# A change to a kernel

A Trainium2 kernel in raw Bass. Each change is traced through the code before it is run; then its result is given, and at the end why.

## The inputs

From the reference program:

~~~python
D_MODEL = 1024
BATCH = 1
SEQ = 256
DEPTH = 2
CHUNK = 64
N_A_LAYERS = DEPTH // 2
N_B_LAYERS = DEPTH - N_A_LAYERS
N_DENSE_LAYERS = (DEPTH + 1) // 2
N_MOE_LAYERS = DEPTH // 2
A_HEADS = 8
A_HEAD_DIM = D_MODEL // A_HEADS
A_WIDTH = A_HEADS * A_HEAD_DIM
A_CONV = 4
A_IN_COLS = 4 * A_WIDTH + 2 * A_HEADS
B_Q_HEADS = 16
B_KV_HEADS = 4
B_HEAD_DIM = 64
B_GROUP = B_Q_HEADS // B_KV_HEADS
WINDOW = 128
WINDOW_CHUNKS = WINDOW // CHUNK
BAND = (WINDOW_CHUNKS + 1) * CHUNK
REL_BUCKETS = 32
REL_MAX_DIST = 128
D_FF = 2816
N_EXPERTS = 8
TOP_K = 2
D_FF_EXPERT = 3584
MOE_BLOCK = 256
EPS = 1e-6
kernel_name = "hybrid_yoco_deltanet_swa_sink_moe"
_drawn_inputs = setup_inputs
def setup_inputs(seed: int = 0) -> dict:
    key = jax.random.key(seed)
    ks = iter(jax.random.split(key, 32))
    f32 = jnp.float32
    def nrm(shape, scale):
        return jax.random.normal(next(ks), shape, f32) * scale
    def gain(shape):
        return 1.0 + nrm(shape, 0.02)
    dt = jnp.exp(jax.random.uniform(next(ks), (N_A_LAYERS, A_HEADS), f32,
                                    math.log(1e-3), math.log(1e-1)))
    return {
        "x": nrm((BATCH, SEQ, D_MODEL), 1.0),
        "attn_norm_w": gain((DEPTH, D_MODEL)),
        "ffn_norm_w": gain((DEPTH, D_MODEL)),
        "a_w_in": nrm((N_A_LAYERS, D_MODEL, A_IN_COLS), D_MODEL ** -0.5),
        "a_conv_w": nrm((N_A_LAYERS, A_CONV, 3 * A_WIDTH), A_CONV ** -0.5),
        "a_a_log": jnp.log(jax.random.uniform(next(ks), (N_A_LAYERS, A_HEADS), f32, 1.0, 16.0)),
        "a_dt_bias": dt + jnp.log(-jnp.expm1(-dt)),
        "a_onorm_w": gain((N_A_LAYERS, A_HEAD_DIM)),
        "a_w_out": nrm((N_A_LAYERS, A_WIDTH, D_MODEL), A_WIDTH ** -0.5),
        "kv_norm_w": gain((D_MODEL,)),
        "w_kv": nrm((D_MODEL, 2 * B_KV_HEADS * B_HEAD_DIM), D_MODEL ** -0.5),
        "b_w_q": nrm((N_B_LAYERS, D_MODEL, B_Q_HEADS * B_HEAD_DIM), D_MODEL ** -0.5),
        "b_sinks": nrm((N_B_LAYERS, B_Q_HEADS), 0.5),
        "b_w_o": nrm((N_B_LAYERS, B_Q_HEADS * B_HEAD_DIM, D_MODEL), (B_Q_HEADS * B_HEAD_DIM) ** -0.5),
        "rel_bias": nrm((REL_BUCKETS, B_Q_HEADS), 0.5),
        "ffn_w_gate": nrm((N_DENSE_LAYERS, D_MODEL, D_FF), D_MODEL ** -0.5),
        "ffn_w_up": nrm((N_DENSE_LAYERS, D_MODEL, D_FF), D_MODEL ** -0.5),
        "ffn_w_down": nrm((N_DENSE_LAYERS, D_FF, D_MODEL), D_FF ** -0.5),
        "moe_router": nrm((N_MOE_LAYERS, D_MODEL, N_EXPERTS), D_MODEL ** -0.5),
        "moe_w_gate": nrm((N_MOE_LAYERS, N_EXPERTS, D_MODEL, D_FF_EXPERT), D_MODEL ** -0.5),
        "moe_w_up": nrm((N_MOE_LAYERS, N_EXPERTS, D_MODEL, D_FF_EXPERT), D_MODEL ** -0.5),
        "moe_w_down": nrm((N_MOE_LAYERS, N_EXPERTS, D_FF_EXPERT, D_MODEL), D_FF_EXPERT ** -0.5),
        "final_norm_w": gain((D_MODEL,)),
    }
def setup_inputs(seed=0):
    import zlib
    import numpy as np
    out = dict(_drawn_inputs(seed))
    spreads = {}
    factors = {'kv_norm_w': 4.477, 'b_sinks': 40.213, 'final_norm_w': 7.971}
    for name, (base, spread) in spreads.items():
        noise = np.random.default_rng([zlib.crc32(name.encode()), seed]).standard_normal(out[name].shape)
        drawn = base * np.exp(spread * noise) if base else spread * noise
        out[name] = __import__('jax').numpy.asarray(drawn.astype(out[name].dtype))
    for name, factor in factors.items():
        out[name] = (out[name] * factor).astype(out[name].dtype)
    return out
~~~

## The kernel

This version passes the check below. Parts that the changes do not touch are left out, as marked.

~~~python
import math
from contextlib import ExitStack
import numpy as np
import concourse.bass as bass
from concourse import mybir
F32 = mybir.dt.float32
F32R = mybir.dt.float32r
I32 = mybir.dt.int32
U32 = mybir.dt.uint32
ALU = mybir.AluOpType
ACT = mybir.ActivationFunctionType
AX = mybir.AxisListType
P = 128
T, D = 256, 1024
NT, KT = T // P, D // P
C = 64
NC = T // C
# ... lines 18 to 25 left out
FF, FS = 2816, 256
E, TOPK = 8, 2
FE, ES = 3584, 512
NF, NE = FF // FS, FE // ES
BLOCK = 128
OVER = TOPK * T // (BLOCK + 1)
ITEMS = E + OVER
EPS = 1e-6
LEVELS = 6
def bucket_table():
    rel = np.arange(RELS) - (2 * C + C - 1)
    nb = BUCKETS // 2
    exact = nb // 2
    dist = np.abs(rel)
    far = np.maximum(dist, 1).astype(np.float32)
    large = exact + (np.log(far / np.float32(exact)) / np.float32(math.log(MAX_DIST / exact))
                     * np.float32(nb - exact)).astype(np.int32)
    large = np.minimum(large, nb - 1)
    return np.where(rel > 0, nb, 0) + np.where(dist < exact, dist, large)
def constants():
    parts, at, off = [], {}, 0
    def add(name, a):
        nonlocal off
        full = np.zeros((P, a.shape[1]), np.float32)
        full[:a.shape[0]] = a
        at[name] = (off, a.shape[1])
        off += a.shape[1]
        parts.append(full)
    r = np.arange(P)
    same = (r[:, None] // C) == (r[None, :] // C)
# ... lines 56 to 61 stand in the diff
    add("upto", same & (r[:, None] <= r[None, :]))
    add("chunk_ones", same)
    for par in range(2):
        add(f"chunk{par}", np.broadcast_to(r[:, None] // C == par, (P, P)))
# ... lines 66 to 68 left out
    add("iota", np.broadcast_to(r[None, :], (P, P)))
# ... lines 70 to 75 left out
    hot = np.zeros((BUCKETS, RELS + 1))
    hot[bucket_table(), np.arange(RELS)] = 1.0
    add("bucket_hot", hot)
    return np.ascontiguousarray(np.concatenate(parts, axis=1).astype(np.float32)), at
class Chain:
    def __init__(self, eng, sem):
        self.eng, self.sem, self.base, self.n = eng, sem, 0, 0
# ... lines 83 to 92 left out
def trunk(nc, ins, consts, cat, out):
    ctx = ExitStack()
    with ctx:
        def sb(name, shape, dt=F32):
            return ctx.enter_context(nc.sbuf_tensor(name, shape, dt))
        def sem(name):
            return ctx.enter_context(nc.semaphore(name))
        slot0 = -(-nc.sbuf_base // 64) * 64
        slot_space = sb("slot_space", [P, 3 * KT * 512 + 16])
        slot = [nc.alloc_sbuf_tensor_at(f"weights{k}", [P, KT * 512], F32, offset=slot0 + 4 * k * KT * 512)
                for k in range(3)]
        h = sb("h", [P, NT, D])
        xt0 = -(-nc.sbuf_base // 64) * 64
        xt_space = sb("xt_space", [P, KT * T + 16])
        xt = nc.alloc_sbuf_tensor_at("xt", [P, KT, T], F32, offset=xt0)
        xn0 = -(-nc.sbuf_base // 64) * 64
        xn_space = sb("xn_space", [P, NT * D + 16])
        xn = nc.alloc_sbuf_tensor_at("xn", [P, NT, D], F32, offset=xn0)
        rows = [sb(f"norm_row{k}", [P, D]) for k in range(2)]
        cst = sb("cst", [P, consts.shape[1]])
        sm = sb("sm", [P, 832])
        router = sb("router", [P, KT, E])
        e_item = sb("e_item", [1, ITEMS + 1], I32)
        n_item = sb("n_item", [1, 1], I32)
        top_idx = sb("top_idx", [P, NT, 8], U32)
        ws0 = -(-nc.sbuf_base // 64) * 64
        ws = nc.alloc_sbuf_tensor_at("ws", [P, 28672], F32, offset=ws0)
        def rounded(name, words, at):
            return nc.alloc_sbuf_tensor_at(name, [P, words], F32R, offset=at)
        whi = [rounded(f"weights_hi{k}", 4096, ws0 + 4 * o_) for k, o_ in enumerate((20480, 16384, 8192))]
        wlo = [rounded(f"weights_lo{k}", 4096, ws0 + 4 * o_) for k, o_ in enumerate((24576, 12288, 4096))]
# ... lines 124 to 126 left out
        x0h = rounded("qkv_x_hi", KT * T, ws0 + 4 * 24064)
        x0l = rounded("qkv_x_lo", KT * T, xn0)
        hTh = rounded("hidden_hi", 512, ws0 + 4 * 1024)
        hTl = rounded("hidden_lo", 512, ws0 + 4 * 1536)
        xth = rounded("x_hi", KT * T, xt0)
        xtl = rounded("x_lo", KT * T, ws0 + 4 * 2048)
# ... lines 133 to 138 stand in the diff
            return cst[:, o:o + n]
        def view(t, off, *dims):
            n = 1
            for d in dims:
                n *= d
            v = t[:, off:off + n]
            if len(dims) == 2:
                return v.rearrange("p (a b) -> p a b", b=dims[1])
            if len(dims) == 3:
                return v.rearrange("p (a b c) -> p a b c", b=dims[1], c=dims[2])
            return v
# ... lines 150 to 154 left out
        d4 = [view(s, 0, 4, D) for s in slot]
        kq = view(ws, 0, 2, H, T)
        vT = view(ws, 4096, H, T)
        conv = view(ws, 6144, 2, T)
        sq = view(ws, 6656, 2, H, T)
# ... lines 160 to 178 left out
        S = view(ws, 27136, H, DH)
# ... lines 180 to 185 left out
        qT2 = view(ws, 2048, PAIRS, T)
        kT2 = view(ws, 4096, KVH, T)
        kN = view(ws, 14336, 2, T)
        vS = view(ws, 5120, NT, T)
        biasR = view(ws, 6144, PAIRS, BAND)
        bias = view(ws, 7680, PAIRS, BAND)
        sc = [view(ws, 9216 + 2048 * k, PAIRS, T) for k in range(2)]
        pT = [view(ws, 13312 + 512 * k, 4, P) for k in range(2)]
        Pm = view(ws, 2048, NT, P)
# ... lines 195 to 200 stand in the diff
        alog = view(sm, 120, 8)
        dtb = view(sm, 128, 8)
        beta = view(sm, 136, NT, 8)
# ... lines 204 to 208 left out
        kbs = view(sm, 280, NU)
        ssq = view(sm, 712, 2, NU)
        rkq = view(sm, 744, 2, NU)
# ... lines 212 to 217 stand in the diff
        sink = view(sm, 344, PAIRS)
        mxa = view(sm, 352, PAIRS)
        den = view(sm, 368, PAIRS)
# ... lines 221 to 229 left out
        wgt = view(sm, 492, NT, 8)
        pos = view(sm, 508, NT, 8)
# ... lines 232 to 236 left out
        ei = view(sm, 566, ITEMS + 1)
        posi = view(sm, 600, NT, ITEMS + 1)
        wi = view(sm, 640, NT, ITEMS + 2)
        posc = view(sm, 690, NT)
# ... lines 241 to 248 left out
        s_ss, s_rstd, s_xn, s_tp = sem("s_ss"), sem("s_rstd"), sem("s_xn"), sem("s_tp")
# ... lines 250 to 252 left out
        s_h = sem("s_h")
# ... lines 254 to 280 left out
            sem(n) for n in ("s_sc", "s_scb", "s_sub", "s_exp", "s_esk", "s_p", "s_pt", "s_pTc", "s_pv", "s_oT2"))
        s_aw = sem("s_aw")
        s_router, s_log, s_gd, s_ge, s_selr, s_posmm, s_items = (
# ... lines 284 to 289 stand in the diff
        s_out = sem("s_out")
        s_first, s_first_f = sem("s_first"), sem("s_first_f")
        PRE = [3, 3, 3]
# ... lines 293 to 302 left out
        moe = Mlp(m_g, m_u, m_t, m_d, m_act, m_hid, m_hT, m_hTl, NF, KT * ES)
# ... lines 304 to 309 left out
        def _(sp):
            sp.dma_start(h[:, :, :], ins["x"][0].rearrange("(t p) d -> p t d", p=P)).then_inc(s_x, 16)
            def load(k, dst, src, free=None, count=0):
                if free is not None:
                    sp.wait_ge(free, count)
                sp.dma_start(dst, src).then_inc(loaded[k], 16)
            sp.wait_ge(s_const, 16)
# ... lines 317 to 326 left out
            df = view(slot[2], 0, 2, D)
            def ffn_gu(k, w, s, free, count):
                load(k, gf[k], w[:, bass.ds(s * FS, FS)].rearrange("(k p) n -> p k n", p=P), free, count)
            def ffn_d(s, free, count):
                load(2, df, wd[bass.ds(s * FS, FS), :].rearrange("(k p) n -> p k n", p=P), free, count)
            ffn_gu(1, wu, 0, s_gate_mm, 4)
            sp.dma_start(first_gate, cols(wg, 0, FS)).then_inc(s_first_f, 16)
# ... lines 334 to 336 left out
            with sp.Fori(2, NF) as s:
# ... lines 338 to 345 left out
            sp.wait_ge(f_g, NF)
            sp.dma_start(view(first_chunk, 0, KT, ES), cols(mg[0], 0, ES)).then_inc(s_first, 16)
            load(0, g8[0], cols(ins["b_w_o"][0], 0, 512), s_vmm2, 1)
            load(1, g8[1], cols(ins["b_w_o"][0], 512, 512), s_qmm, 2)
# ... lines 350 to 355 stand in the diff
            def e_load(i, e, e1, last):
                def gu(k, w, x, f, s):
                    load(k, g8[k], w[bass.ds(x, 1), :, bass.ds(f * ES, ES)].rearrange("e (k p) n -> p (e k) n", p=P),
                         w_lo[k], s * 2 + 2 * NF)
                def dn(f, s):
                    load(2, d4[2],
                         md[bass.ds(e, 1), bass.ds(f * ES, ES), :].rearrange("e (k p) n -> p (e k) n", p=P),
                         w_lo[2], s * 2 + 2 * NF)
                with sp.Fori(2, NE) as f:
                    gu(0, mg, e, f, i * NE + f)
                    gu(1, mu, e, f, i * NE + f)
                    dn(f - 1, i * NE + (f - 1))
                if not last:
                    gu(0, mg, e1, 0, i * NE + NE)
                    gu(1, mu, e1, 0, i * NE + NE)
                dn(NE - 1, i * NE + (NE - 1))
                if not last:
                    gu(0, mg, e1, 1, i * NE + (NE + 1))
                    gu(1, mu, e1, 1, i * NE + (NE + 1))
                    load(2, d4[2],
                         md[bass.ds(e1, 1), 0:ES, :].rearrange("e (k p) n -> p (e k) n", p=P),
                         w_lo[2], i * (2 * NE) + (2 * NE + 2 * NF))
            with sp.Fori(0, n_more) as i:
                e = sp.value_load(e_item[0:1, bass.ds(i, 1)], min_val=0, max_val=E - 1)
                e1 = sp.value_load(e_item[0:1, bass.ds(i + 1, 1)], min_val=0, max_val=E - 1)
                e_load(i, e, e1, False)
            e = sp.value_load(e_item[0:1, bass.ds(n_more, 1)], min_val=0, max_val=E - 1)
            e_load(n_more, e, e, True)
            for t in range(NT):
                sp.wait_ge(s_xn, 2 * 5 + t + 1)
                sp.dma_start(out[0, t * P:(t + 1) * P, :], xn[:, t, :]).then_inc(s_out, 16)
            sp.wait_ge(s_out, 16 * NT)
        @block.gpsimd
        def _(pool):
# ... lines 390 to 398 left out
            half2 = K("minus_half")
            def norm_rstd(k):
                for t in range(NT):
                    pool.wait_ge(s_ss, 2 * k + t + 1)
                    rstd(rs[:, k, t:t + 1], ss[:, k, t:t + 1], half2[:, 0:1], s_rstd, 1.0 / D)
# ... lines 404 to 406 left out
            for c in range(1, 6):
                pool.wait_ge(q_hi, 2 * c)
                w_ = slice(2048, 4096)
                pool.tensor_tensor(qlo[c % 3][:, w_], slot[c % 3][:, w_], qhi[(c + 1) % 2][:, w_].bitcast(F32),
                                   ALU.subtract).then_inc(q_lop, 1)
# ... lines 412 to 415 left out
            pool.tensor_tensor(dbeta, many(K("eye64"), NU), wide(brk, C), ALU.mult).then_inc(s_dbeta, 1)
            pool.wait_ge(s_rkq, 1)
            pool.tensor_tensor(drq, many(K("eye64"), NU), wide(rkq[:, 1, :], C), ALU.mult).then_inc(s_dbeta, 1)
# ... lines 419 to 421 left out
            xg = xn[:, :, :].rearrange("p t (h d) -> p (t h) d", d=DH)
# ... lines 423 to 427 left out
            for k in range(1, 5):
                norm_rstd(k)
                if k == 1:
                    pool.wait_ge(s_browc, 1)
                    pool.dma_start(bias_rows.ap(), view(ws, 18432, RELS + 1)[0:QH, :]).then_inc(s_bdram, 16)
                    pool.wait_ge(s_bdram, 16)
                    for hp in range(2):
# ... lines 435 to 440 stand in the diff
            link = Chain(act, ach)
            names = [ins["attn_norm_w"][0:1, :], ins["ffn_norm_w"][0:1, :], None,
                     ins["attn_norm_w"][1:2, :], ins["ffn_norm_w"][1:2, :], None]
            names[2] = ins["kv_norm_w"].rearrange("(a n) -> a n", a=1)
            names[5] = ins["final_norm_w"].rearrange("(a n) -> a n", a=1)
            def row_load(k):
                if k >= 2:
                    act.wait_ge(s_xn, 2 * (k - 2) + 2)
                act.dma_start(rows[k % 2][:, :], names[k].to_broadcast([P, D])).then_inc(s_row[k % 2], 16)
            def squares(k, h_done=None, base=0, tiles=range(NT)):
                for t in tiles:
                    if h_done is not None:
# ... lines 453 to 456 left out
            def turned(k, groups=range(4)):
                if k not in NATIVE:
                    for g in groups:
                        t, q = divmod(g, 2)
                        act.wait_ge(s_tp, 4 * k + g + 1)
                        act.activation(view(xth, 0, KT, T)[:, 4 * q:4 * q + 4, t * P:(t + 1) * P],
                                       bank[6 + q][:, :].rearrange("p (a b) -> p a b", b=P),
                                       ACT.Copy).then_inc(s_xth, 1)
                    return
                for g in (0, 2):
                    act.wait_ge(s_tp, 4 * k + g + 1)
                    act.activation(xt[:, 0:4, (g // 2) * P:(g // 2 + 1) * P],
                                   bank[6][:, :].rearrange("p (a b) -> p a b", b=P), ACT.Copy).then_inc(s_xta, 1)
            xt_junk = view(ws, 0, D)
# ... lines 471 to 474 left out
            act.dma_start(wtail, w_in[0][:, 4 * D:4 * D + 16].rearrange("(k p) n -> p k n", p=P)).then_inc(s_tlin, 16)
# ... lines 476 to 480 left out
            for t in range(NT):
                act.wait_ge(s_xta, t + 1)
                act.wait_ge(s_xtv, t + 1)
                act.activation(view(x0h, 0, KT, T)[:, :, t * P:(t + 1) * P], xt[:, :, t * P:(t + 1) * P],
                               ACT.Copy).then_inc(s_x0h, 1)
            def q_round(c):
# ... lines 487 to 489 left out
                for j in range(2):
                    w_ = slice(2048 * j, 2048 * j + 2048)
                    act.activation(qhi[(c + 1) % 2][:, w_], slot[c % 3][:, w_], ACT.Copy).then_inc(q_hi, 1)
# ... lines 493 to 502 left out
            act.activation(beta, tail[:, :, 0:8], ACT.Exp, scale=-1.0).then_inc(s_bexp, 1)
# ... lines 504 to 507 left out
            act.activation(nx, nx, ACT.Ln, bias=K("one")).then_inc(s_soft, 1)
# ... lines 509 to 528 left out
            for lv in range(1, LEVELS):
                for g in range(2):
                    n = 2 * lv + g
                    act.wait_ge(s_X, n + 1)
                    act.activation(xs[:, g * 8:(g + 1) * 8, :], bank[g][:, :].rearrange("p (a b) -> p a b", b=C),
                                   ACT.Copy).then_inc(s_xs, 1)
            for g in range(2):
                act.wait_ge(s_wmm, g + 1)
                for par in range(2):
                    act.activation(wT[:, 8 * g:8 * g + 8, par, :], bank[2 + par][:, :].rearrange("p (a b) -> p a b", b=C),
                                   ACT.Copy).then_inc(s_w, 1)
# ... lines 540 to 552 left out
            for g in range(4):
                act.wait_ge(s_otp, g + 1)
                act.activation(xt[:, 4 * (g % 2):4 * (g % 2) + 4, (g // 2) * P:(g // 2 + 1) * P],
                               bank[(5, 7, 0, 1)[g]][:, :].rearrange("p (a b) -> p a b", b=P),
                               ACT.Copy).then_inc(s_ot, 1)
            def w_round(m, k, s, freed=None, count=0):
# ... lines 559 to 563 left out
                for j in range(2):
                    act.activation(whi[k][:, j * n:(j + 1) * n], slot[k][:, j * n:(j + 1) * n],
                                   ACT.Copy).then_inc(w_hi[k], 1)
            w_round(ffn, 1, 0)
            act.wait_ge(s_first_f, 16)
            for j in range(2):
                act.activation(view(whi[0], 1024 * j, 4, FS), first_gate[:, 4 * j:4 * j + 4, :],
                               ACT.Copy).then_inc(w_hi[0], 1)
# ... lines 572 to 581 left out
            def hid_round(m, s):
                act.wait_ge(m.t, s + 1)
                act.activation(hTh[:, :], bank[2][:, :], ACT.Copy).then_inc(m.hT, 1)
            def rounds(m, s, extra=None, more=True, down=True):
                silu(m, s)
                hid_round(m, s - 1)
                if more:
                    w_round(m, 0, s + 1, m.g, s + 1)
                    w_round(m, 1, s + 1, m.u, s + 1)
                if extra is not None:
                    extra()
                if down:
                    w_round(m, 2, s, m.d, s)
# ... lines 595 to 603 left out
            squares(2, s_h, 4)
# ... lines 605 to 607 left out
            act.activation(kN.rearrange("p a b -> p (a b)"), bank[0][:, :], ACT.Copy).then_inc(s_kT, 1)
            kT4 = kT2.rearrange("p (j par) t -> p j par t", par=2)
            own, other = (view(bank[b], 0, 2, T) for b in (0, 1))
            for par in range(2):
                act.activation(kT4[par * C:par * C + C, :, par, :], own[par * C:par * C + C, :, :], ACT.Copy)
            act.wait_ge(s_kmm, 2)
            for par in range(2):
                a = act.activation(kT4[C - par * C:P - par * C, :, par, :], other[C - par * C:P - par * C, :, :],
                                   ACT.Copy)
# ... lines 617 to 620 left out
            for g in range(4):
                act.wait_ge(s_qmm, g + 1)
                act.activation(qT2[:, 2 * g:2 * g + 2, :], bank[3 + g % 2][:, :].rearrange("p (a b) -> p a b", b=T),
                               ACT.Copy, scale=HD ** -0.5).then_inc(s_qT, 1)
# ... lines 625 to 630 left out
            for n in range(NC):
                for g in range(PAIRS // 2):
# ... lines 633 to 640 left out
                    if nk == 1 or w == P:
                        act.activation(dst[0:w, 0:2 * nk, :], src[0:w, 0:2 * nk, :], ACT.Copy).then_inc(s_pTc, 2)
                    else:
                        act.activation(dst[:, 0:2, :], src[:, 0:2, :], ACT.Copy).then_inc(s_pTc, 1)
                        act.activation(dst[0:w, 2:4, :], src[0:w, 2:4, :], ACT.Copy).then_inc(s_pTc, 1)
            act.wait_ge(s_first, 16)
            for j in range(2):
                w_ = slice(2048 * j, 2048 * j + 2048)
                act.activation(whi[0][:, w_], first_chunk[:, w_], ACT.Copy).then_inc(w_hi[0], 1)
            squares(4, s_h, 8)
            turned(4)
            w_round(moe, 1, 0)
            act.wait_ge(s_gd, 1)
            act.activation(gt[:, :, 1], gt[:, :, 1], ACT.Exp).then_inc(s_ge, 1)
            def gathered(n):
# ... lines 656 to 671 stand in the diff
                if not last:
                    rounds(moe, s0 + NE, extra=lambda: out_half(i))
            gathered(0)
            silu(moe, 0, True)
            w_round(moe, 0, 1, m_g, 1)
            w_round(moe, 1, 1, m_u, 1)
            w_round(moe, 2, 0)
            act.wait_ge(s_items, 1)
            n_more = act.value_load(n_item[0:1, 0:1], min_val=E - 1, max_val=ITEMS - 1)
            with act.Fori(0, n_more) as i:
                e_pass(i, False)
# ... lines 683 to 690 stand in the diff
            link = Chain(dve, vch)
            def norm_x(k, t):
                if t == 0:
                    dve.wait_ge(s_row[k % 2], 16 * (k // 2 + 1))
                dve.wait_ge(s_rstd, 2 * k + t + 1)
                dve.scalar_tensor_tensor(out=xn[:, t, :], in0=h[:, t, :], scalar=rs[:, k, t:t + 1],
                                         in1=rows[k % 2][:, :], op0=ALU.mult, op1=ALU.mult).then_inc(s_xn, 1)
# ... lines 698 to 710 left out
            def convolve(ct):
# ... lines 712 to 715 left out
                link(dve.tensor_scalar(dst, src[:, 0:T], cw[:, 72 + ct:73 + ct], None, ALU.mult))
                for sh in range(1, CONV):
                    w = (CONV - 1 - sh) * 24 + ct
                    i_ = dve.scalar_tensor_tensor(out=dst[:, sh:T], in0=src[:, 0:T - sh], scalar=cw[:, w:w + 1],
                                                  in1=dst[:, sh:T], op0=ALU.mult, op1=ALU.add)
# ... lines 721 to 724 left out
                if ct == 0:
                    for t in range(NT):
                        dve.wait_ge(s_x0h, t + 1)
                        v = lambda x: view(x, 0, KT, T)[:, :, t * P:(t + 1) * P]
                        dve.tensor_tensor(v(x0l), xt[:, :, t * P:(t + 1) * P], v(x0h).bitcast(F32),
                                          ALU.subtract).then_inc(s_x0l, 1)
                if ct % 4 == 0 and ct < 20:
                    c = ct // 4 + 1
                    dve.wait_ge(q_hi, 2 * c - 1)
                    dve.tensor_tensor(qlo[c % 3][:, 0:2048], slot[c % 3][:, 0:2048],
                                      qhi[(c + 1) % 2][:, 0:2048].bitcast(F32), ALU.subtract).then_inc(q_lo, 1)
# ... lines 736 to 755 left out
            dve.tensor_tensor(lgtri, many(K("tri"), NU), wide(lgf, C), ALU.mult).then_inc(s_lgtri, 1)
# ... lines 757 to 802 left out
            for lv in range(LEVELS):
                for g in range(2):
# ... lines 805 to 807 left out
                    dve.tensor_tensor(um[:, us, :], U[:, us, :], many(K(f"level{lv}"), 8), ALU.mult).then_inc(s_um, 1)
                if lv == 0:
                    dve.wait_ge(s_um, 2)
                for g in range(2):
                    us = slice(8 * g, 8 * g + 8)
                    if lv == 0:
                        link(dve.tensor_tensor(tT[:, us, :], eye, um[:, us, :], ALU.subtract))
                        dve.wait_ge(s_X, g + 1)
                        dve.tensor_tensor(tm[:, us, :], eye, bank[g][:, :].rearrange("p (a b) -> p a b", b=C),
                                          ALU.subtract).then_inc(s_T, 1)
                    else:
# ... lines 819 to 824 left out
                        dve.tensor_tensor(t_, t_, half_cols(bank[[4, 6][g]][:, :].rearrange("p (a b) -> p a b", b=C),
                                                            lv, 1), ALU.subtract).then_inc(s_T, 1)
# ... lines 827 to 842 left out
            for n in range(NC):
# ... lines 844 to 848 left out
                for q in range(2):
                    dve.tensor_tensor(vnew[r, 4 * q:4 * q + 4, :], u[r, t * H + 4 * q:t * H + 4 * q + 4, :],
                                      bank[q][r, :].rearrange("p (a b) -> p a b", b=DH), ALU.subtract).then_inc(s_v, 1)
# ... lines 852 to 876 left out
            def add_h(t, sem_in, base, banks, first):
                for q in range(2):
                    dve.wait_ge(sem_in, base + 2 * t + q + 1)
                    hs = h[:, t, q * 512:q * 512 + 512]
                    dve.tensor_tensor(hs, hs, bank[banks[2 * t + q]][:, :], ALU.add).then_inc(s_h, 1)
                dve.wait_ge(s_h, first + 2 * t + 2)
            def w_rest(m, k, s):
                n = m.cols // 2
                for j in range(2):
                    dve.wait_ge(w_hi[k], s * 2 + (2 * m.first + j + 1))
                    c = slice(j * n, j * n + n)
                    dve.tensor_tensor(wlo[k][:, c], slot[k][:, c], whi[k][:, c].bitcast(F32),
                                      ALU.subtract).then_inc(w_lo[k], 1)
            def x_rest(t):
                for q in range(2):
                    dve.wait_ge(s_xth, 2 * t + q + 1)
                    v = lambda x: view(x, 0, KT, T)[:, 4 * q:4 * q + 4, t * P:(t + 1) * P]
                    dve.tensor_tensor(v(xtl), bank[6 + q][:, :].rearrange("p (a b) -> p a b", b=P),
                                      v(xth).bitcast(F32), ALU.subtract).then_inc(s_xtl, 1)
            w_rest(ffn, 1, 0)
            for j in range(2):
                dve.wait_ge(w_hi[0], j + 1)
                dve.tensor_tensor(view(wlo[0], 1024 * j, 4, FS), first_gate[:, 4 * j:4 * j + 4, :],
                                  view(whi[0], 1024 * j, 4, FS).bitcast(F32), ALU.subtract).then_inc(w_lo[0], 1)
# ... lines 901 to 912 left out
            def hid_rest(m, s):
                dve.wait_ge(m.hT, s + 1)
                dve.tensor_tensor(hTl[:, :], bank[2][:, :], hTh[:, :].bitcast(F32), ALU.subtract).then_inc(m.hTl, 1)
            def rests(m, s, extra=None, more=True, down=True):
                hid_rest(m, s - 1)
                if more:
                    w_rest(m, 0, s + 1)
                hidden(m, s)
                if more:
                    w_rest(m, 1, s + 1)
                if extra is not None:
                    extra()
                if down:
                    w_rest(m, 2, s)
# ... lines 927 to 932 left out
            rests(ffn, NF - 1, more=False, down=False)
# ... lines 934 to 954 left out
            for n in range(NC):
# ... lines 956 to 973 left out
                link(dve.tensor_tensor(esk, sink, mxa, ALU.subtract))
                dve.tensor_tensor(s_[:, :, k0:k1], s_[:, :, k0:k1], wide(mxa, L), ALU.subtract).then_inc(s_sub, 1)
# ... lines 976 to 983 left out
            heads_out(NC - 1)
            link(dve.memset(ei, 0.0))
            link(dve.memset(posi, -1.0))
# ... lines 987 to 994 stand in the diff
                dve.tensor_tensor(wlo[0][:, w_], first_chunk[:, w_], whi[0][:, w_].bitcast(F32),
                                  ALU.subtract).then_inc(w_lo[0], 1)
            for t in range(NT):
# ... lines 998 to 1000 left out
            w_rest(moe, 1, 0)
# ... lines 1002 to 1007 left out
            dve.tensor_tensor(gt[:, :, 1], top8[:, :, 1], top8[:, :, 0], ALU.subtract).then_inc(s_gd, 1)
# ... lines 1009 to 1012 left out
            io8 = many(K("iota")[:, 0:8], NT)
# ... lines 1014 to 1018 left out
            link(dve.tensor_tensor(wgt, oh1, oh2, ALU.add))
            dve.wait_ge(s_posmm, 1)
            link(dve.scalar_tensor_tensor(out=pos, in0=view(bank[4], 0, NT, 8), scalar=1.0, in1=sel,
                                          op0=ALU.add, op1=ALU.mult))
# ... lines 1023 to 1032 stand in the diff
                    c = slice(q * 512, (q + 1) * 512)
                    dve.tensor_tensor(xel[:, c], bank[5 + q][:, :], xeh[:, c].bitcast(F32),
# ... lines 1035 to 1064 stand in the diff
            for k in range(1, 8):
                link(dve.tensor_tensor(rank[:, k:k + 1], rank[:, k - 1:k], over[:, k - 1:k], ALU.add))
            link(dve.tensor_copy(ei[:, 0:8], K("iota")[:, 0:8]))
            link(dve.tensor_copy(posi[:, :, 0:8], pos))
            link(dve.tensor_copy(wi[:, :, 1:9], wgt))
            for k in range(OVER):
                link(dve.tensor_scalar(ohk, rank, float(k), None, ALU.is_equal))
                link(dve.tensor_tensor(ohk, ohk, over, ALU.mult))
                link(dve.tensor_tensor(cntx, ohk, K("iota")[:, 0:8], ALU.mult))
                link(dve.tensor_reduce(ei[:, 8 + k:9 + k], cntx, AX.X, ALU.add))
                link(dve.tensor_tensor(tmp8, pos, many(ohk, NT), ALU.mult))
                link(dve.tensor_reduce(posi[:, :, 8 + k], tmp8, AX.X, ALU.add))
                link(dve.tensor_tensor(tmp8, wgt, many(ohk, NT), ALU.mult))
                link(dve.tensor_reduce(wi[:, :, 9 + k], tmp8, AX.X, ALU.add))
            link(dve.tensor_scalar(posi[:, :, 8:8 + OVER], posi[:, :, 8:8 + OVER], float(-BLOCK), None, ALU.add))
            link(dve.tensor_copy(e_item[0:1, :], ei[0:1, :]))
            link(dve.tensor_scalar(nover, nover, float(E - 1), None, ALU.add))
            dve.tensor_copy(n_item[0:1, :], nover[0:1, :]).then_inc(s_items, 1)
            dve.wait_ge(s_items, 1)
            n_more = dve.value_load(n_item[0:1, 0:1], min_val=E - 1, max_val=ITEMS - 1)
            w_rest(moe, 0, 1)
            hidden(moe, 0, True)
            w_rest(moe, 1, 1)
            w_rest(moe, 2, 0)
            with dve.Fori(0, n_more) as i:
                link.loop(i, 2)
                e_pass(i, False)
            link.end(n_more)
# ... lines 1093 to 1102 stand in the diff
            ident = K("ident")
            def turn(k, tiles=range(NT)):
                for t in tiles:
                    pe.wait_ge(s_xn, 2 * k + t + 1)
                    for q in range(2):
# ... lines 1108 to 1111 left out
                        for j in range(4):
                            kt = 4 * q + j
                            m = pe.transpose(bank[6 + q][:, j * P:(j + 1) * P], xn[:, t, kt * P:(kt + 1) * P], ident)
# ... lines 1115 to 1125 left out
            pe.transpose(bank[7][:, 0:96], convrow[0:96, :], ident[0:96, 0:96]).then_inc(s_cwt, 1)
            tail = view(bank[5], 0, NT, 16)
            pe.wait_ge(s_tlin, 16)
            for t in range(NT):
                for kt in range(KT):
                    m = pe.matmul(tail[:, t, :], xt[:, kt, t * P:(t + 1) * P], wtail[:, kt, :],
                                  start=kt == 0, stop=kt == KT - 1)
# ... lines 1133 to 1137 left out
            def qkv(c):
# ... lines 1139 to 1144 left out
                for j in range(4):
# ... lines 1146 to 1149 left out
                    for kt in range(KT):
                        dst, first, last = bank[ct % 2][:, 0:T], kt == 0, kt == KT - 1
                        if c:
                            wh, wl = view(qhi[(c + 1) % 2], 0, KT, 512), view(qlo[c % 3], 0, KT, 512)
                            m = product(dst, wh[:, kt, col], wl[:, kt, col], view(x0h, 0, KT, T)[:, kt, :],
                                        view(x0l, 0, KT, T)[:, kt, :], first, last)
# ... lines 1156 to 1325 left out
            def project(t, slots, counts, banks, done, halves=range(2)):
                for q in halves:
                    pe.wait_ge(loaded[slots[q]], 16 * counts[q])
# ... lines 1329 to 1353 left out
            def f_proj(k, s, done, free):
                pe.wait_ge(w_lo[k], s * 2 + 2)
                pe.wait_ge(free, s)
# ... lines 1357 to 1382 left out
            pe.wait_ge(s_h, 4)
# ... lines 1384 to 1454 left out
            def values(n):
# ... lines 1456 to 1460 left out
                for g in range(4):
# ... lines 1462 to 1464 left out
                    for kk in range(nk):
                        rows_ = w if kk == nk - 1 else P
                        for j in range(2):
                            m = pe.transpose(bank[6 + m_ % 2][0:rows_, (2 * kk + j) * P:(2 * kk + j + 1) * P],
                                             sc[n % 2][:, 2 * g + j, kk * P:kk * P + rows_], ident)
# ... lines 1470 to 1500 left out
            for t in range(NT):
                for kt in range(KT):
                    m = pe.matmul(bank[3][:, t * E:(t + 1) * E], xt[:, kt, t * P:(t + 1) * P], router[:, kt, :],
                                  start=kt == 0, stop=kt == KT - 1)
            m.then_inc(s_log, 1)
            pe.wait_ge(s_selr, 1)
            pe.matmul(bank[4][:, 0:8], K("before"), sel[:, 0, :], start=True, stop=True)
            pe.matmul(bank[4][:, 8:16], K("ones"), sel[:, 0, :], start=True, stop=False)
# ... lines 1509 to 1515 stand in the diff
                        for t in range(NT):
# ... lines 1517 to 1533 stand in the diff
            eh, el = view(xeh, 0, KT, P), view(xel, 0, KT, P)
            def e_proj(k, s, done, free=None):
                if free is not None:
                    pe.wait_ge(free, s)
                wh, wl = view(whi[k], 0, KT, ES), view(wlo[k], 0, KT, ES)
                for kt in range(KT):
                    if kt % 4 == 0:
                        pe.wait_ge(w_lo[k], s * 2 + (2 * NF + kt // 4 + 1))
                    m = product(bank[k][:, :], eh[:, kt, :], el[:, kt, :], wh[:, kt, :], wl[:, kt, :],
                                kt == 0, kt == KT - 1)
                m.then_inc(done, 1)
            def e_turn(s):
                pe.wait_ge(m_hid, s + 1)
                for j in range(4):
                    m = pe.transpose(bank[2][:, j * P:(j + 1) * P], hid[:, j * P:(j + 1) * P], ident)
                m.then_inc(m_t, 1)
            def e_down(s, start, stop):
                pe.wait_ge(m_hTl, s + 1)
                wh, wl = view(whi[2], 0, 4, D), view(wlo[2], 0, 4, D)
# ... lines 1553 to 1560 left out
            def e_step(s, between=None, start=False, stop=False):
                e_proj(0, s, m_g, m_act)
                e_turn(s - 1)
                e_proj(1, s, m_u, m_hid)
                if between is not None:
                    between()
                e_down(s - 1, start, stop)
# ... lines 1568 to 1585 stand in the diff
                else:
# ... lines 1587 to 1593 stand in the diff
            pe.wait_ge(s_items, 1)
            n_more = pe.value_load(n_item[0:1, 0:1], min_val=E - 1, max_val=ITEMS - 1)
            with pe.Fori(0, n_more) as i:
# ... lines 1597 to 1603 stand in the diff
    nc = bacc.Bacc("TRN2", target_bir_lowering=False, num_devices=1)
    arrays, aps = {}, {}
    for n, a in inputs.items():
        a = np.ascontiguousarray(a)
        arrays["in_" + n] = a
        aps[n] = nc.dram_tensor("in_" + n, a.shape, mybir.dt.from_np(a.dtype), kind="ExternalInput").ap()
    table, at = constants()
    arrays["in_consts"] = table
    consts = nc.dram_tensor("in_consts", table.shape, F32, kind="ExternalInput").ap()
    out = nc.dram_tensor("out", (1, T, D), F32, kind="ExternalOutput").ap()
    trunk(nc, aps, consts, at, out)
    return run(nc, [arrays], core_ids=[0]).results[0]["out"]
~~~

## The check

Each version is built for the chip and then run in the instruction-level simulator with its race detector on. The run must end, and the outputs must be finite and agree with the reference within bounds. A version can fail by a data race, a semaphore race, a deadlock, NaN or inf, wrong values, a read of memory that it has not written, or a refusal by the build. The simulator fills memory that was never written with NaN and refuses most reads of bytes that still belong to an earlier tile.

## Change 1, to the kernel above

~~~diff
--- before.py
+++ after.py
@@ -56,6 +56,8 @@
     j, i = (r % C)[:, None], np.arange(C)[None, :]
     add("ident", np.eye(P))
     add("one", np.ones((P, 1)))
+    add("token", r[:, None] + np.array([[-T, P - T]]))
+    add("spare_row", T + r[:, None])
     add("minus_half", np.full((P, 2 * NU), -0.5))
     add("ones", np.ones((P, P)))
     add("later", same & (r[:, None] > r[None, :]))
@@ -133,6 +135,9 @@
         xeh = rounded("expert_x_hi", KT * P, xt0)
         xel = rounded("expert_x_lo", KT * P, xt0 + 4 * KT * P)
         bank = [ctx.enter_context(nc.psum_tensor(f"bank{k}", [P, 512], F32)) for k in range(8)]
+        slot_row = [sb(f"slot_row{k}", [P, 1], U32) for k in range(2)]
+        xn_rows = nc.dram_tensor("xn_rows", (T + P, D), F32, kind="Internal").ap()
+        h_rows = nc.dram_tensor("h_rows", (T + P, D), F32, kind="Internal").ap()
         bias_rows = nc.dram_tensor("bias_rows", (QH, RELS + 1), F32, kind="Internal")
         def K(name):
             o, n = cat[name]
@@ -195,6 +200,8 @@
         PT = view(ws, 2304, T)
         ye = view(ws, 2560, D)
         sel = view(ws, 3584, NT, E)
+        slot_rhs = view(ws, 3600, NT, 2)
+        xg_e = xn[:, 0, :]
         ss = view(sm, 0, 6, NT)
         rs = view(sm, 12, 6, NT)
         cw = view(sm, 24, CONV * 24)
@@ -212,6 +219,7 @@
         brk = view(sm, 776, NU)
         kds = view(sm, 792, NU)
         egq = view(sm, 808, NU)
+        w_next, w_now = view(sm, 824, 1), view(sm, 825, 1)
         sso = view(sm, 296, NU)
         rso = view(sm, 312, NU)
         sinkrow = view(sm, 328, QH)
@@ -284,6 +292,8 @@
             sem(n) for n in ("s_router", "s_log", "s_gd", "s_ge", "s_selr", "s_posmm", "s_items"))
         m_P, m_gath, m_X, m_Pt, m_PT = (sem(n) for n in ("m_P", "m_gath", "m_X", "m_Pt", "m_PT"))
         m_Xl = sem("m_Xl")
+        s_rows, m_slot, m_next, m_now = (sem(n) for n in ("s_rows", "m_slot", "m_next", "m_now"))
+        m_rows, m_added, s_hback = (sem(n) for n in ("m_rows", "m_added", "s_hback"))
         m_g, m_u, m_t, m_d = (sem(n) for n in ("m_g", "m_u", "m_t", "m_d"))
         m_hTl = sem("m_hTl")
         m_act, m_hid, m_hT, m_y, m_sc, m_h = (sem(n) for n in ("m_act", "m_hid", "m_hT", "m_y", "m_sc", "m_h"))
@@ -350,6 +360,14 @@
             load(2, d4[2], md[0][0:ES, :].rearrange("(k p) n -> p k n", p=P), s_qmm, 4)
             load(0, g8[0], cols(mg[0], ES, ES), s_aw, 3)
             load(1, g8[1], cols(mu[0], 0, ES), s_aw, 4)
+            for t in range(NT):
+                sp.wait_ge(s_h, 8 + 2 * t + 2)
+                sp.dma_start(h_rows[t * P:(t + 1) * P, :], h[:, t, :]).then_inc(s_rows, 16)
+            sp.dma_start(h_rows[T:T + P, :], h[:, 0, :]).then_inc(s_rows, 16)
+            for t in range(NT):
+                sp.wait_ge(s_xn, 2 * 4 + t + 1)
+                sp.dma_start(xn_rows[t * P:(t + 1) * P, :], xn[:, t, :]).then_inc(s_rows, 16)
+            sp.dma_start(xn_rows[T:T + P, :], xn[:, 0, :]).then_inc(s_rows, 16)
             load(1, g8[1], cols(mu[0], ES, ES), w_lo[1], 2 * NF + 2)
             sp.wait_ge(s_items, 1)
             n_more = sp.value_load(n_item[0:1, 0:1], min_val=E - 1, max_val=ITEMS - 1)
@@ -435,6 +453,24 @@
                         pool.dma_start(biasR[hp * C:(hp + 1) * C, :, :],
                                        bass.AP(tensor=bias_rows, offset=hp * (RELS + 1),
                                                ap=[[1, C], [2 * (RELS + 1), PAIRS], [1, BAND]])).then_inc(s_bR, 16)
+            pool.memset(w_now, 0.0).then_inc(m_added, 16)
+            pool.wait_ge(s_items, 1)
+            n_more = pool.value_load(n_item[0:1, 0:1], min_val=E - 1, max_val=ITEMS - 1)
+            with pool.Fori(0, n_more) as i:
+                pool.wait_ge(m_next, i * 2 + 4)
+                pool.wait_ge(s_rows, 16 * 6)
+                pool.indirect_dma_start(out=xg_e, out_offset=None, in_=xn_rows[:, :],
+                                        in_offset=bass.IndirectOffsetOnAxis(ap=slot_row[0][:, 0:1], axis=0),
+                                        compute_op=ALU.bypass).then_inc(m_rows, 16)
+                pool.wait_ge(m_y, i * 2 + 2)
+                pool.wait_ge(m_now, i + 1)
+                pool.wait_ge(s_rows, 16 * 6)
+                pool.indirect_dma_start(out=h_rows[:, :],
+                                        out_offset=bass.IndirectOffsetOnAxis(ap=slot_row[1][:, 0:1], axis=0),
+                                        in_=ye, in_offset=None, compute_op=ALU.add).then_inc(m_added, 16)
+            pool.wait_ge(m_added, n_more * 16 + 16)
+            pool.wait_ge(s_rows, 16 * 6)
+            pool.dma_start(h[:, :, :], h_rows[0:T, :].rearrange("(t p) d -> p t d", p=P)).then_inc(s_hback, 16)
             norm_rstd(5)
         @block.scalar
         def _(act):
@@ -656,16 +692,21 @@
                 for q in range(2):
                     act.wait_ge(m_gath, n * 2 + (q + 1))
                     act.activation(xeh[:, q * 512:(q + 1) * 512], bank[5 + q][:, :], ACT.Copy).then_inc(m_X, 1)
-            def turned_back(i):
-                act.wait_ge(m_Pt, i + 1)
+            def turned_back():
+                act.wait_ge(m_Pt, 1)
                 act.activation(PT, bank[7][:, 0:T], ACT.Copy).then_inc(m_PT, 1)
-            def out_half(i):
+            def out_half(i, last=False):
                 act.wait_ge(m_d, i * NE + NE)
-                act.activation(ye[:, 0:512], bank[3][:, :], ACT.Copy).then_inc(m_y, 1)
+                act.wait_ge(m_added, i * 16 + 16)
+                if last:
+                    act.activation(ye[:, 0:512], bank[3][:, :], ACT.Copy).then_inc(m_y, 1)
+                else:
+                    act.wait_ge(m_now, i + 1)
+                    act.activation(ye[:, 0:512], bank[3][:, :], ACT.Copy, scale=w_now).then_inc(m_y, 1)
             def e_pass(i, last):
                 s0 = i * NE
                 rounds(moe, s0 + 1)
-                rounds(moe, s0 + 2, extra=lambda: turned_back(i))
+                rounds(moe, s0 + 2, extra=turned_back if last else None)
                 with act.Fori(3, NE - 1) as f:
                     rounds(moe, s0 + f)
                 rounds(moe, s0 + (NE - 1), extra=None if last else lambda: gathered(i + 1), more=not last, down=not last)
@@ -683,8 +724,8 @@
             e_pass(n_more, True)
             hid_round(moe, n_more * NE + (NE - 1))
             w_round(moe, 2, n_more * NE + (NE - 1), m_d, n_more * NE + (NE - 1))
-            out_half(n_more)
-            act.wait_ge(m_h, n_more * 4 + 8)
+            out_half(n_more, True)
+            act.wait_ge(m_h, 4)
             squares(5)
         @block.vector
         def _(dve):
@@ -987,8 +1028,6 @@
             link(dve.memset(wi, 0.0))
             link(dve.memset(rank, 0.0))
             link(dve.memset(wcur, 0.0))
-            dve.memset(ye, 0.0).then_inc(m_y, 2)
-            dve.memset(PT, 0.0).then_inc(m_PT, 1)
             for j in range(2):
                 dve.wait_ge(w_hi[0], 2 * NF + j + 1)
                 w_ = slice(2048 * j, 2048 * j + 2048)
@@ -1023,10 +1062,25 @@
             link(dve.tensor_scalar(pos, pos, -1.0, None, ALU.add))
             for t in range(NT):
                 dve.tensor_scalar(Pm[:, t, :], K("iota"), pos[:, t, 0:1], None, ALU.is_equal).then_inc(m_P, 1)
+            dve.tensor_tensor(slot_rhs[:, :, 0], K("token"), pos[:, :, 0], ALU.subtract).then_inc(m_P, 1)
+            dve.tensor_copy(slot_rhs[:, :, 1], wgt[:, :, 0]).then_inc(m_P, 1)
             def one_hot(n):
+                dve.wait_ge(m_slot, n)
                 link(dve.tensor_copy(posc, posi[:, :, bass.ds(n, 1)].rearrange("p a b -> p (a b)")))
                 for t in range(NT):
                     dve.tensor_scalar(Pm[:, t, :], K("iota"), posc[:, t:t + 1], None, ALU.is_equal).then_inc(m_P, 1)
+                dve.tensor_tensor(slot_rhs[:, :, 0], K("token"), posc, ALU.subtract).then_inc(m_P, 1)
+                dve.tensor_copy(slot_rhs[:, :, 1:2], wi[:, :, bass.ds(n + 1, 1)]).then_inc(m_P, 1)
+            def slots(n):
+                dve.wait_ge(m_slot, n + 1)
+                dve.tensor_tensor(slot_row[0][:, 0:1], bank[7][:, 0:1], K("spare_row"), ALU.add).then_inc(m_next, 1)
+                dve.tensor_copy(w_next, bank[7][:, 1:2]).then_inc(m_next, 1)
+            def advance(i):
+                dve.wait_ge(m_added, i * 16 + 16)
+                dve.wait_ge(m_next, i * 2 + 2)
+                link(dve.tensor_copy(slot_row[1][:, 0:1], slot_row[0][:, 0:1]))
+                dve.tensor_copy(w_now, w_next).then_inc(m_now, 1)
+                dve.wait_ge(m_now, i + 1)
             def gathered(n):
                 for q in range(2):
                     dve.wait_ge(m_X, n * 2 + (q + 1))
@@ -1035,30 +1089,35 @@
                                       ALU.subtract).then_inc(m_Xl, 1)
             def scattered(n, half_):
                 if half_ == 0:
+                    dve.wait_ge(s_hback, 16)
                     link(dve.tensor_copy(wcur, wi[:, :, bass.ds(n, 1)].rearrange("p a b -> p (a b)")))
                 for t in range(NT):
                     q = 2 * half_ + t
-                    dve.wait_ge(m_sc, n * 4 + (q + 1))
+                    dve.wait_ge(m_sc, q + 1)
                     hs = h[:, t, half_ * 512:half_ * 512 + 512]
                     dve.scalar_tensor_tensor(out=hs, in0=bank[5 + q % 2][:, :], scalar=wcur[:, t:t + 1], in1=hs,
                                              op0=ALU.mult, op1=ALU.add).then_inc(m_h, 1)
-            def out_half(i):
+            def out_half(i, last=False):
                 dve.wait_ge(m_d, i * NE + NE)
-                dve.tensor_copy(ye[:, 512:D], bank[4][:, :]).then_inc(m_y, 1)
+                if last:
+                    dve.wait_ge(m_added, i * 16 + 16)
+                    dve.tensor_copy(ye[:, 512:D], bank[4][:, :]).then_inc(m_y, 1)
+                else:
+                    dve.tensor_scalar(ye[:, 512:D], bank[4][:, :], w_now, None, ALU.mult).then_inc(m_y, 1)
             def e_pass(i, last):
                 s0 = i * NE
                 def second():
-                    scattered(i, 1)
-                    dve.wait_ge(m_Pt, i + 1)
-                    one_hot(i + 1)
-                rests(moe, s0 + 1, extra=lambda: scattered(i, 0))
-                rests(moe, s0 + 2, extra=second)
+                    advance(i)
+                    slots(i + 1)
+                rests(moe, s0 + 1, extra=None if last else lambda: one_hot(i + 1))
+                rests(moe, s0 + 2, extra=None if last else second)
                 with dve.Fori(3, NE - 1) as f:
                     rests(moe, s0 + f)
                 rests(moe, s0 + (NE - 1), extra=None if last else lambda: gathered(i + 1), more=not last, down=not last)
                 if not last:
                     rests(moe, s0 + NE, extra=lambda: out_half(i))
             gathered(0)
+            slots(0)
             link(dve.tensor_copy(cnt, bank[4][:, 16:24]))
             link(dve.tensor_scalar(over, cnt, float(BLOCK), None, ALU.is_gt))
             link(dve.tensor_reduce(nover, over, AX.X, ALU.add))
@@ -1093,10 +1152,10 @@
             e_pass(n_more, True)
             hid_rest(moe, n_more * NE + (NE - 1))
             w_rest(moe, 2, n_more * NE + (NE - 1))
-            out_half(n_more)
+            out_half(n_more, True)
             for half_ in range(2):
                 scattered(n_more + 1, half_)
-            dve.wait_ge(m_h, n_more * 4 + 8)
+            dve.wait_ge(m_h, 4)
             norm_xn(5)
         @block.tensor
         def _(pe):
@@ -1509,7 +1568,7 @@
             pe.matmul(bank[4][:, 8:16], K("before"), sel[:, 1, :], start=False, stop=True)
             pe.matmul(bank[4][:, 16:24], K("ones"), sel[:, 0, :], start=True, stop=False)
             pe.matmul(bank[4][:, 16:24], K("ones"), sel[:, 1, :], start=False, stop=True).then_inc(s_posmm, 1)
-            def gather(n):
+            def first_gather():
                 for q in range(2):
                     for j in range(4):
                         kt = 4 * q + j
@@ -1517,17 +1576,32 @@
                             m = pe.matmul(bank[5 + q][:, j * P:(j + 1) * P], xn[:, t, kt * P:(kt + 1) * P],
                                           Pm[:, t, :], start=t == 0, stop=t == NT - 1)
                     m.then_inc(m_gath, 1)
-            def scatter(n, half_):
+            def slots(n, free=None):
+                pe.wait_ge(m_P, n * 4 + 4)
+                if free is not None:
+                    pe.wait_ge(m_next, free)
+                for t in range(NT):
+                    m = pe.matmul(bank[7][:, 0:2], Pm[:, t, :], slot_rhs[:, t, :], start=t == 0, stop=t == NT - 1)
+                m.then_inc(m_slot, 1)
+            def turn_rows(i):
+                pe.wait_ge(m_rows, i * 16 + 16)
+                for q in range(2):
+                    for j in range(4):
+                        kt = 4 * q + j
+                        m = pe.transpose(bank[5 + q][:, j * P:(j + 1) * P], xg_e[:, kt * P:(kt + 1) * P], ident)
+                    m.then_inc(m_gath, 1)
+            def scatter(i, half_):
                 if half_ == 0:
-                    pe.wait_ge(m_PT, n + 1)
-                    pe.wait_ge(m_y, n * 2 + 2)
+                    pe.wait_ge(m_PT, 1)
+                    pe.wait_ge(m_y, i * 2 + 2)
                 for t in range(NT):
                     q = 2 * half_ + t
                     if half_:
-                        pe.wait_ge(m_h, n * 4 + (q - 1))
+                        pe.wait_ge(m_h, q - 1)
                     pe.matmul(bank[5 + q % 2][:, :], PT[:, t * P:(t + 1) * P], ye[:, half_ * 512:(half_ + 1) * 512],
                               start=True, stop=True).then_inc(m_sc, 1)
             def turn_back(i):
+                pe.wait_ge(m_next, i * 2 + 2)
                 for t in range(NT):
                     m = pe.transpose(bank[7][:, t * P:(t + 1) * P], Pm[:, t, :], ident)
                 m.then_inc(m_Pt, 1)
@@ -1568,18 +1642,15 @@
             def e_pass(i, last):
                 s0 = i * NE
                 def second():
-                    scatter(i, 1)
-                    turn_back(i)
-                def ahead():
-                    for t in range(NT):
-                        pe.wait_ge(m_P, i * 2 + (NT + t + 1))
-                    pe.wait_ge(m_h, i * 4 + 4)
-                    gather(i + 1)
-                e_step(s0 + 1, lambda: scatter(i, 0), start=True)
+                    if last:
+                        turn_back(i)
+                    else:
+                        slots(i + 1, i * 2 + 2)
+                e_step(s0 + 1, start=True)
                 e_step(s0 + 2, second)
                 with pe.Fori(3, NE - 1) as f:
                     e_step(s0 + f)
-                e_step(s0 + (NE - 1), None if last else ahead)
+                e_step(s0 + (NE - 1), None if last else lambda: turn_rows(i))
                 if last:
                     e_turn(s0 + (NE - 1))
                     e_down(s0 + (NE - 1), False, True)
@@ -1587,7 +1658,8 @@
                     pe.wait_ge(m_Xl, i * 2 + 4)
                     e_step(s0 + NE, stop=True)
             pe.wait_ge(m_P, 2)
-            gather(0)
+            first_gather()
+            slots(0)
             pe.wait_ge(m_Xl, 2)
             e_proj(0, 0, m_g)
             e_proj(1, 0, m_u)
@@ -1597,7 +1669,7 @@
                 e_pass(i, False)
             e_pass(n_more, True)
             for half_ in range(2):
-                scatter(n_more + 1, half_)
+                scatter(n_more, half_)
 def kernel(**inputs):
     import concourse.bacc as bacc
     from concourse.bass_utils import run_bass_kernel_spmd as run
~~~

### Trace

1. Hunks, in order.
- Constants `token` ([P,2], r-256 and r-128) and `spare_row` (256+r).
- U32 `slot_row[0..1]`; DRAM `xn_rows`, `h_rows`, [384,1024].
- `slot_rhs` at ws 3600:3604; `xg_e = xn[:, 0, :]`.
- `w_next`, `w_now` at sm 824, 825.
- Semaphores `s_rows`, `m_slot`, `m_next`, `m_now`, `m_rows`, `m_added`, `s_hback`.
- SP: six stores on `s_rows`.
- Pool: memset on `m_added` by 16; loop of gather into `xg_e` and scatter-add of `ye` into `h_rows`; reload of `h`.
- ACT: `turned_back` only on the last pass; `out_half` scales by `w_now`; final wait `m_h` 4.
- DVE: memsets of `ye` and `PT` go, with `m_y`+2 and `m_PT`+1; four `m_P` increments per item; new `slots`, `advance`; `scattered` only at the end.
- PE: `first_gather`, `slots` into `bank[7][:, 0:2]`, `turn_rows` into banks 5 and 6; the waits on `m_P` and `m_h` in `ahead` go.

2. Space and legality. `sel` ends at 3600 and `wlo[2]` starts at 4096; `egq` takes 808:824 with NU=16, and sm has 832 words. Neither new view overlaps. Pool touches no PSUM. The Trainium skill (DMA: Bandwidth & Descriptors) ties indirect and accumulating DMA to GpSimd, where both are issued. It also requires unique scatter indices. An empty slot r sums to 0 and gets row 256+r. A filled slot gets token-256-pos+256+pos = token, for tile 1 as well (r-128+256 = r+128). Indices are unique and lie in 0..383, and all 384 rows are stored first.

3. `m_added` mixes incrementers. `pool.memset(w_now, 0.0).then_inc(m_added, 16)` is a compute increment on the semaphore that the scatter DMA also raises by 16. The Trainium skill (DMA: Bandwidth & Descriptors) says a DMA semaphore is to be dedicated and must be 0 at first DMA use; here it stands at 16. Is the count itself ambiguous? Scatter 0 waits `m_y` 2, whose ACT half waits `m_added` 16, so the memset alone meets that value. Scatter i+1 waits `m_y` 2i+4, whose ACT half waits `m_added` 16i+32, full completion of scatter i. One scatter is in flight at a time, so the values are unambiguous. Whether build or simulator enforces the rule is not visible; it remains a risk.

4. `s_rows`. Six DMAs share it, and every wait is `16 * 6`, the full total, so partial counts cannot mislead. The two spare-row stores read `h[:, 0, :]` and `xn[:, 0, :]` after SP's waits for both tiles. The first overwrite of `xg_e` and the reload of `h` both follow `pool.wait_ge(s_rows, 16 * 6)`. The stores sit ahead of SP's later loads and need only `s_h` 12 and `s_xn` 10, which depend on earlier loads.

5. `m_P`, `m_slot`, `m_next`. Item 0 gives `m_P` 1..4, and `one_hot(n)` brings it to 4n+4. `pe.wait_ge(m_P, 2)` is met by the two `Pm` writes on the in-order DVE queue. `slots(n)` waits 4n+4: 4, 8, and 32 for n=7. `one_hot(n)` waits `m_slot` n, raised by the last matmul of `slots(n-1)`, before rewriting `Pm` and `slot_rhs`; `first_gather` precedes `slots(0)` on PE. PE `slots(i+1)` waits `m_next` 2i+2, so DVE has finished both reads of bank 7. `turn_back(n_more)` waits the same count for item `n_more`. ACT reads bank 7 only after `m_Pt` 1.

6. Deadlock within a pass. PE step s0+2 runs `slots` after `e_proj(1)`, needing `one_hot(i+1)` from DVE's rests(s0+1). DVE's `second` in rests(s0+2) waits `m_slot` i+2, before `w_rest(2, s0+2)`, which PE needs only in step s0+3. `advance(i)` waits for scatter i-1, which needs only the `out_half` calls at the end of pass i-1. Pool trip i needs `m_next` 2i+4 from pass i, and PE waits `m_rows` at s0+6. No cycle appears.

7. `slot_row` and weights. `advance(i)` copies `slot_row[0]` (item i) after `m_next` 2i+2. It ends on `dve.wait_ge(m_now, i + 1)`, before `slots(i+1)` overwrites both sources. Did the gather of item i finish reading `slot_row[0]`? `gathered(i)` on DVE follows `turn_rows(i-1)`, which waited `m_rows` 16i. `slot_row[1]` and `w_now` are rewritten after `m_added` 16i+16, which covers scatter i-1 and, through `m_y`, both scaled copies. The scatter waits `m_now` i+1, which rides the copy after the linked one.

8. `xg_e` overwrite. Gather trip 0 waits `m_next` 4, downstream of PE `slots(1)`, issued after `first_gather` read `xn`. Trip i is downstream of `slots(i+1)`, issued after `turn_rows(i-1)`. The Trainium skill (TensorE: Matmul & The Clock Gate) states that matmuls end in program order, and a transpose is a matmul. `m_rows` has one gather in flight by the same chain. The final `norm_xn(5)` writes `xn` after the last `gathered`.

9. Banks 5 and 6. `turn_rows(i)` lost `m_h`, but nothing scatters there inside the loop now. The earlier readers, `gathered(i)`, are covered by `pe.wait_ge(m_Xl, i * 2 + 4)` of the previous pass, or by `m_Xl` 2 for item 0. The final scatter is covered the same way.

10. `ye`. ACT's write waits `m_added` 16i+16. DVE's non-last `out_half` has no such wait, but `advance(i)` earlier in that pass made it. The last one waits explicitly. `m_y` now starts at 0 and reaches 2i+2 after item i, matching Pool and `scatter(n_more, …)`. Banks 3 and 4 were freed by `scatter(i, 0)`'s wait on `m_y`, which stood in step s0+1 before `e_down(s0, start=True)`. That wait is removed.

11. Does anything else order item i+1's first `e_down` after the reads of banks 3 and 4 in `out_half(i)`? With s0 now the first step of pass i+1, `out_half(i)` sits in rounds(s0) on ACT and rests(s0) on DVE. `e_down(s0)` waits `m_hTl` s0+1, raised by `hid_rest(s0)` in rests(s0+1), after DVE's `out_half`. That waits `m.hT`, raised by `hid_round(s0)` in rounds(s0+1), after ACT's `out_half`. Both queues are in order, and `w_rest(2, s0)` also follows on DVE. The order holds through later instructions of the same engines. Part of `e_down` is left out.

12. Final item. `Pm` still holds item `n_more`, since the last pass skips `one_hot`. `wi[n+1]` is item n's weight, used alike in `one_hot` and `scattered(n_more + 1)`. `h` is reloaded after `m_added` 16·n_more+16, and `s_hback` gates the additions. `m_sc` and `m_h` run 1..4. `PT` is fully written before use. From item 1 on, empty slots now gather finite spare rows with weight 0; on the last item their `PT` rows are zero.

13. Weighing. Counts, indices and values close, and no race is certain. The riskiest accesses are the scatter-add reading `ye` and `slot_row[1]`, closed by `pool.wait_ge(m_y, i * 2 + 2)` and `pool.wait_ge(m_now, i + 1)`, and the bank 3 and 4 reuse of step 11. One departure from a stated rule is step 3: the scatter DMA's semaphore is shared with a memset and is not 0 at first use, on every schedule. Its waits are unambiguous, so a pass is forecast, with that rule the main doubt.

Verdict before the run: it passes the check (chance of passing: 55 in 100).

### Result

The version failed with a data race.

~~~text
RaceCondition: Single-core race (core 0)
WRITE(ws_54) without proper synchronization with prior op WRITE(slot_row0) which is DVE instruction #449, but this WRITE is only synchronized with DVE instructions through #448.
Prior Instruction I-2065 : DVE TensorTensor wait:S[m_slot]>=1 out=[dt.uint32@slot_row0_set:[[1, 128], [1, 1]]] in=[dt.float32@bank7_set:[[512, 128], [1, 1]], dt.float32@cst_set+131:[[2276, 128], [1, 1]]] op=AluOpType.add  update:S[m_next]++1
Current Instruction I-894 : ACT Activation wait:S[m_g]>=1 out=[dt.float32@ws_54_set:[[28672, 128], [1, 512]]] in=[dt.float32@bank0_set:[[512, 128], [1, 512]], 0, 1, 0] func=ActivationFunctionType.Silu  update:S[m_act]++1
~~~

## Trying a fix

The ACT Silu (I-894, waiting `m_g` 1) writes `ws_54`, columns 0:512; the prior DVE add (I-2065, waiting `m_slot` 1) writes `slot_row0`. Different names collide because they share bytes. `ws` is placed with `alloc_sbuf_tensor_at` at the rounded `nc.sbuf_base` and, unlike `slot`, `xt` and `xn`, has no `sb` space tensor reserving its range. The change's later `slot_row = [sb(...)]` is therefore handed the start of `ws`. The Silu is ordered only through DVE #448, not #449; beyond the race, it could destroy row indices. Trace step 2 checked the views but not these allocations. Repair must give both rows their own bytes: allocating them before `ws0` is read does so. A wait would leave the overlap. `slot_row1` has the same fault and moves too; `bank` is PSUM, `xn_rows` and `h_rows` DRAM.

~~~diff
--- before.py
+++ after.py
@@ -118,4 +118,5 @@
         n_item = sb("n_item", [1, 1], I32)
         top_idx = sb("top_idx", [P, NT, 8], U32)
+        slot_row = [sb(f"slot_row{k}", [P, 1], U32) for k in range(2)]
         ws0 = -(-nc.sbuf_base // 64) * 64
         ws = nc.alloc_sbuf_tensor_at("ws", [P, 28672], F32, offset=ws0)
@@ -136,5 +137,4 @@
         xel = rounded("expert_x_lo", KT * P, xt0 + 4 * KT * P)
         bank = [ctx.enter_context(nc.psum_tensor(f"bank{k}", [P, 512], F32)) for k in range(8)]
-        slot_row = [sb(f"slot_row{k}", [P, 1], U32) for k in range(2)]
         xn_rows = nc.dram_tensor("xn_rows", (T + P, D), F32, kind="Internal").ap()
         h_rows = nc.dram_tensor("h_rows", (T + P, D), F32, kind="Internal").ap()
~~~

With both rows allocated first, `ws0` lies above them and the Silu no longer touches their bytes. The printed tensors before `ws` take about 95,000 bytes per partition and `ws` 114,688, roughly 209,700 of about 212,800, so the small shift should fit. Counts are unchanged: DVE still links twice per loop trip, as `link.loop(i, 2)` expects. The main doubt is a hidden fault in the indirect DMAs or the mixed `m_added`, whose waits appear ordered. Chance of passing: 77 in 100.

The patched version stopped with an error in the simulator.

~~~text
RuntimeError: Attempt to update semaphore #237 m_added in software dma but it must start at 0 and instead its value is 16
~~~

### A second try, on top of the first

The first try's cause held: the `ws_54` and `slot_row0` race is gone, and a fault it hid shows. The message names `m_added` in a software DMA, holding 16 where it must start at 0. That 16 comes from the change's `pool.memset(w_now, 0.0).then_inc(m_added, 16)`; scatter 0 in Pool's loop is the first DMA to raise the semaphore. Trace step 3 named this risk. Only the scatters may raise it, so each count must fall by 16: after scatters 0 to i-1 it is 16i, and at the end `n_more * 16`. The memset has no other use, because `advance(0)` writes `w_now` and ACT waits `m_now` 1 before reading it. Removing the memset therefore suffices without another semaphore. All four waits change; `m_rows` and `s_hback` already start at 0.

~~~diff
--- before.py
+++ after.py
@@ -454,5 +454,4 @@
                                        bass.AP(tensor=bias_rows, offset=hp * (RELS + 1),
                                                ap=[[1, C], [2 * (RELS + 1), PAIRS], [1, BAND]])).then_inc(s_bR, 16)
-            pool.memset(w_now, 0.0).then_inc(m_added, 16)
             pool.wait_ge(s_items, 1)
             n_more = pool.value_load(n_item[0:1, 0:1], min_val=E - 1, max_val=ITEMS - 1)
@@ -469,5 +468,5 @@
                                         out_offset=bass.IndirectOffsetOnAxis(ap=slot_row[1][:, 0:1], axis=0),
                                         in_=ye, in_offset=None, compute_op=ALU.add).then_inc(m_added, 16)
-            pool.wait_ge(m_added, n_more * 16 + 16)
+            pool.wait_ge(m_added, n_more * 16)
             pool.wait_ge(s_rows, 16 * 6)
             pool.dma_start(h[:, :, :], h_rows[0:T, :].rearrange("(t p) d -> p t d", p=P)).then_inc(s_hback, 16)
@@ -698,5 +697,5 @@
             def out_half(i, last=False):
                 act.wait_ge(m_d, i * NE + NE)
-                act.wait_ge(m_added, i * 16 + 16)
+                act.wait_ge(m_added, i * 16)
                 if last:
                     act.activation(ye[:, 0:512], bank[3][:, :], ACT.Copy).then_inc(m_y, 1)
@@ -1077,5 +1076,5 @@
                 dve.tensor_copy(w_next, bank[7][:, 1:2]).then_inc(m_next, 1)
             def advance(i):
-                dve.wait_ge(m_added, i * 16 + 16)
+                dve.wait_ge(m_added, i * 16)
                 dve.wait_ge(m_next, i * 2 + 2)
                 link(dve.tensor_copy(slot_row[1][:, 0:1], slot_row[0][:, 0:1]))
@@ -1101,5 +1100,5 @@
                 dve.wait_ge(m_d, i * NE + NE)
                 if last:
-                    dve.wait_ge(m_added, i * 16 + 16)
+                    dve.wait_ge(m_added, i * 16)
                     dve.tensor_copy(ye[:, 512:D], bank[4][:, :]).then_inc(m_y, 1)
                 else:
~~~

Scatter 0 now finds `m_added` at 0. On item 0 the waits for 0 pass at once, as nothing earlier reads `ye` or `slot_row[1]`; item i waits for scatter i-1 in full, and Pool reloads `h` after all of them. Scatter i follows `m_y` 2i+2, hence both engines' waits, so no increment races a wait. The remaining doubt is a fault later in the loop or the final scatter, which the run had not reached. Chance of passing: 77 in 100.

The patched version passed the check.

The run confirms that the version with both patches passes the simulator's check; it was not run on a chip. Moving the rows ended the sharing of bytes, and the second patch leaves `m_added` to the scatter DMAs, so both faults are cured. No ordering is added, and nothing the change set out to do is given up: the memset it drops wrote a `w_now` that nothing read. `ws` itself still reserves no bytes, so an `sb` call added after its placement could bring the first fault back.

## Why change 1 failed

`alloc_sbuf_tensor_at` names an address and reserves nothing. The rule comes from the code: `slot`, `xt` and `xn` each get a `_space` tensor from `sb` to hold their bytes. In the earlier passing kernel no printed `sb` call follows the placement of `ws`. Lines 124 to 126, which do follow it, are left out; that they keep no `sb` allocation off the start of `ws` is read from the reported race.

The second rule is the one that step 3 cites, as it applies to a software DMA: its semaphore is dedicated and must be 0 at its first DMA use. The message shows that the simulator enforces the start at 0 for a software DMA, even where every wait's count is unambiguous.

A chip would be harmed by the shared bytes too (not run): if the later Silu calls write the same 512 words (the body of `silu` is left out), they overwrite `slot_row[0]` before `advance` copies it, whatever the order, so the scatter-add gets wrong row indices. The gather follows `slots` directly and races with the next Silu.

The trace in hindsight. Step 2 checked the views `slot_rhs`, `w_next` and `w_now`, and never asked where `slot_row` is placed. Step 1 only listed that allocation and no step checked it. The missing `_space` tensor for `ws`, set against the three placements that have one, would have shown the overlap.

"Neither new view overlaps" is also too strong: `slot_rhs` at 3600:3604 lies inside `xtl` (words 2048 to 4096 of `ws`), which the step did not examine; no run reported it. Step 7 listed only DVE writers of `slot_row` and missed the Silu writes to the same bytes, so step 13's "no race is certain" is false. Step 13 also named other accesses as the riskiest; the reported race is on `slot_row[0]`. Its "indices and values close", and step 2's "Indices are unique and lie in 0..383", hold only for the values as `slots` computes them, not once a Silu has written those bytes.

Step 3 found the second fault. Its recount of `m_added` holds, but a rule that is broken on every schedule was weighed as a risk and outvoted by unambiguous waits. The first try kept that memset too and counted it as a doubt; its run stopped there. The patched version keeps the order that step 3 recounted, with each count lower by 16.

To carry over. When a change adds an `sb` allocation to a kernel that also places tensors with `alloc_sbuf_tensor_at` at an offset taken from `nc.sbuf_base`, check that every earlier placed tensor has its bytes reserved; one without a reservation needs one, or has to stay after the last `sb` call. Check as well that a semaphore which a software DMA raises is still at 0 at its first DMA use.
